# A change to a kernel

A Trainium2 kernel in raw Bass. Each change is traced through the code before it is run; then its result is given, and at the end why.

## The inputs

From the reference program:

~~~python
D_MODEL = 1024
BATCH = 1
SEQ = 256
DEPTH = 2
DA_HEADS = 4
DA_HEAD_DIM = 64
DA_WIDTH = DA_HEADS * 2 * DA_HEAD_DIM
CONV_CH = 512
CONV_WIDTH = 31
SB_HEADS = 8
SB_HEAD_DIM = 64
SB_WIDTH = SB_HEADS * SB_HEAD_DIM
N_BRANCH = 3
Q_BLOCK = 128
ROPE_THETA = 10000.0
MAX_POS_OFFSET = 1024
EPS = 1e-6
NEG_INF = -1e30
IN_SIZES = (DA_WIDTH, DA_WIDTH, DA_WIDTH, 2 * CONV_CH, SB_WIDTH, SB_WIDTH, SB_WIDTH, N_BRANCH * D_MODEL)
IN_COLS = sum(IN_SIZES)
IN_SPLITS = tuple(int(v) for v in np.cumsum(IN_SIZES)[:-1])
N_EXPERTS = 64
TOP_K = 8
N_GROUPS = 8
TOPK_GROUPS = 4
EXPERT_FF = 256
SHARED_FF = 256
ROUTED_SCALE = 2.5
EXPERT_BLOCK = 128
ROPE_THETA_2 = 500000.0
NEG = -1e30
GROUP_WIDTH = D_MODEL // 4
D_MIX = 4 * GROUP_WIDTH
MLA_HEADS = 4
MLA_NOPE = 64
MLA_ROPE = 32
MLA_QK = MLA_NOPE + MLA_ROPE
MLA_V = GROUP_WIDTH // MLA_HEADS
MLA_Q_RANK = 256
MLA_KV_RANK = 128
CONV_WIDTH_2 = 3
SG_CHUNK = 128
SG_GROUPS = 4
SG_GDIM = GROUP_WIDTH // SG_GROUPS
MOBA_HEADS = 4
def setup_inputs(seed=0):
    out = dict(first_inputs(seed))
    for name, value in second_inputs(seed + 1).items():
        if name != "x":
            out[name + "_2"] = value
    return out
def setup_inputs(seed=0):
    import zlib
    import numpy as np
    out = dict(_drawn_inputs(seed))
    spreads = {}
    factors = {'norm_mix_g': 3.433,
     'qn_g': 4.321,
     'kn_g': 6.071,
     'lam_q1': 3.756,
     'lam_k1': 5.643,
     'subln_g': 3.95,
     'b_dw': 4.658,
     'conv_ln_g': 5.285,
     'conv_ln_b': 8.0,
     'b_proj_b': 4.709,
     'mla_q_norm_g_2': 8.0,
     'mla_kv_norm_g_2': 8.0,
     'mla_q_g_2': 8.0,
     'mla_k_nope_g_2': 8.0,
     'mla_k_rope_g_2': 8.0,
     'sg_ln_g_2': 3.977,
     'sg_ln_b_2': 8.0,
     'moba_q_g_2': 8.0,
     'moba_k_g_2': 8.0}
    for name, (base, spread) in spreads.items():
        noise = np.random.default_rng([zlib.crc32(name.encode()), seed]).standard_normal(out[name].shape)
        drawn = base * np.exp(spread * noise) if base else spread * noise
        out[name] = __import__('jax').numpy.asarray(drawn.astype(out[name].dtype))
    for name, factor in factors.items():
        out[name] = (out[name] * factor).astype(out[name].dtype)
    return out
~~~

## The kernel

This version passes the check below. Parts that the changes do not touch are left out, as marked.

~~~python
from contextlib import ExitStack
import math
import numpy as np
import concourse.bass as bass
from concourse import mybir
F32 = mybir.dt.float32
I32 = mybir.dt.int32
BF16 = mybir.dt.bfloat16
F32R = mybir.dt.float32r
ALU = mybir.AluOpType
ACT = mybir.ActivationFunctionType
AX = mybir.AxisListType
# ... lines 13 to 17 left out
DEPTH = 2
# ... lines 19 to 27 left out
N_EXPERTS, N_GROUPS, TOPK_GROUPS, TOP_K, FF = 64, 8, 4, 8, 256
PER_GROUP = N_EXPERTS // N_GROUPS
ROUTED_SCALE = 2.5
PAIRS = 2
TILES = 4
SLOTS = P // TILES
RING_X = 5
FORMED = 4
def round_plan():
    rounds, at = [], 0
    for n in range(26):
        if n < 2 or (n % 2 and n > 5):
            kind = (0, 0, 1, 1)
        elif n % 2 == 0:
# ... lines 42 to 46 left out
    assert at == N_EXPERTS
# ... lines 48 to 51 left out
LAST_ROUND = [max(n for n in range(NR) if p in PLAN[n]) for p in range(N_EXPERTS)]
FIRST_COL = [min(TILES * n + j for n in range(NR) for j in range(TILES) if PLAN[n][j] == p) for p in range(N_EXPERTS)]
COLS = TILES * NR
RANK_96, RANK_64, RANK_32 = FORMED, FORMED + 2, FORMED + 2 + 32
PASSES = SEQ // SLOTS
# ... lines 57 to 80 left out
    def at(self, layer, k=1):
# ... lines 82 to 109 left out
def bank_plan(names, psum, sems, before, use=Use):
    fulls, frees = [0] * BANKS, [0] * BANKS
    places = []
    for i, name in enumerate(names):
        b = i % BANKS
        key = name[1] if use is Once else name
        key = key if isinstance(key, str) else key[0]
        places.append((name, b, fulls[b], frees[b]))
        if not key.startswith("-"):
            frees[b] += 1
            if not key.startswith("="):
                fulls[b] += 1
    full = [Signal(sems[0][b], fulls[b], before[0][b]) for b in range(BANKS)]
    free = [Signal(sems[1][b], frees[b], before[1][b]) for b in range(BANKS)]
    uses = {name: use(psum[b], full[b], free[b], kf, ke) for name, b, kf, ke in places}
    return uses, full, free
def broadcast(ap, axis, n):
    a = ap.unsqueeze(axis)
    shape = list(a.shape)
    shape[axis] = n
    return a.to_broadcast(shape)
def constants(nc, A, K, scratch, sem):
    two_pi = 2 * math.pi
    c1 = 6.28125
    c2 = float(np.float32(round((two_pi - c1) * 2 ** 21) / 2 ** 21))
    c3 = two_pi - c1 - c2
    magic = 1.5 * 2 ** 23
    pi_in = 3.1415925
    at = [0]
    def sb(*shape, dt=F32):
        n = int(np.prod(shape))
        piece = scratch[:, at[0]:at[0] + n]
        at[0] += n
        piece = piece if dt == F32 else piece.bitcast(dt)
        return piece.rearrange("p (a b) -> p a b", b=shape[1]) if len(shape) == 2 else piece
    pos_i, pos_f = sb(2, T, dt=I32), sb(2, T)
    inv = sb(N_FREQ)
    ang, turns, red, wrap = (sb(T, N_FREQ) for _ in range(4))
    c_col, c_sig = sb(KT), sb(KT)
    ramp_i, part_i, token_i = sb(SLOTS + 1, dt=I32), sb(1, dt=I32), sb(SEQ, dt=I32)
    key_i, rank_i, key_pick = sb(N_EXPERTS, dt=I32), sb(COLS, dt=I32), sb(N_EXPERTS)
    loaded, c_loaded, x_loaded = [sem(n) for n in ("loaded", "c_loaded", "x_loaded")]
    from_pool, from_dve, from_act = [sem(n) for n in ("constants_from_pool", "constants_from_dve", "constants_from_act")]
    counts_zeroed, inv_ready, masks_ready = 1, 2, 3
    c_act_ready, ang_ready = 1, 2
    c_sig_ready, tables_ready = 1, 2
    def sync_part(sp):
        sp.dma_start(c_col[:], A["c"].rearrange("o (p k) -> p (o k)", k=KT)).then_inc(c_loaded, 16)
        for w, name in enumerate(("positions", "positions_2")):
            with nc.allow_non_contiguous_dma(reason="256 positions, one per partition"):
                sp.dma_start(pos_i[:, w, :], A[name].rearrange("o (t p) -> p (o t)", p=P)).then_inc(loaded, 16)
        for t in range(T):
            sp.dma_start(K.x[:, t, :], A["x"][0, t * P:(t + 1) * P, :]).then_inc(x_loaded, 16)
    def pool_part(pool):
        nc.gpsimd.memset(K.passes_before[:], 0)
        pool.drain().then_inc(from_pool, 1)
        for (first, count, _), theta, dim in zip(ROPES, (10000.0, 500000.0, 500000.0), (64, 32, 16)):
            for i in range(count):
                value = float(np.float32(theta) ** np.float32(-2.0 * i / dim))
                last = nc.gpsimd.memset(inv[:, first + i:first + i + 1], value)
        last.then_inc(from_pool, 1)
        nc.gpsimd.memset(K.eps[:], EPS)
        nc.gpsimd.memset(K.ones[:], 1.0)
        nc.gpsimd.memset(K.mean_conv[:], 1.0 / CONV_CH)
        for m in (K.ident, K.causal_neg, K.strict_neg):
            nc.gpsimd.memset(m[:], 0.0)
        for layer in range(DEPTH):
            li = 0.8 - 0.6 * math.exp(-0.3 * layer)
            nc.gpsimd.memset(K.lam_init[:, layer:layer + 1], li)
            nc.gpsimd.memset(K.lam_rest[:, layer:layer + 1], 1.0 - li)
        nc.gpsimd.memset(K.lower8[:], 1.0)
        nc.gpsimd.memset(K.passes_before_f[:], 0.0)
        nc.gpsimd.iota(key_i[:], pattern=[[-1, N_EXPERTS]], base=0, channel_multiplier=0)
        ranks = rank_i.rearrange("p (n j) -> p n j", j=TILES)
        for j in range(TILES):
            nc.gpsimd.iota(ranks[:, 0:2, j], pattern=[[2, 2]], base=j // 2, channel_multiplier=0)
            nc.gpsimd.iota(ranks[:, 2::2, j], pattern=[[1 if j < 2 else 2, 12]], base=RANK_64 if j < 2 else RANK_32 + j - 2,
                           channel_multiplier=0)
            nc.gpsimd.iota(ranks[:, 3:6:2, j], pattern=[[1, 2]], base=RANK_96 if j < 3 else RANK_32 + 24, channel_multiplier=0)
            nc.gpsimd.iota(ranks[:, 7::2, j], pattern=[[2, 10]], base=RANK_64 + 12 + j // 2, channel_multiplier=0)
# ... lines 190 to 210 stand in the diff
        nc.gpsimd.tensor_copy(K.token_row[:], token_i[:])
# ... lines 212 to 217 stand in the diff
        nc.gpsimd.affine_select(out=K.ident[:], in_=K.ident[:], compare_op=ALU.not_equal, fill=1.0, base=0,
                                pattern=square, channel_multiplier=1)
        nc.gpsimd.affine_select(out=K.causal_neg[:], in_=K.causal_neg[:], compare_op=ALU.is_ge, fill=NEG, base=0,
                                pattern=square, channel_multiplier=1)
        nc.gpsimd.affine_select(out=K.strict_neg[:], in_=K.strict_neg[:], compare_op=ALU.is_gt, fill=NEG, base=0,
                                pattern=[[1, P]], channel_multiplier=-1)
        nc.gpsimd.affine_select(out=K.strict_01[:], in_=K.ones[:], compare_op=ALU.is_gt, fill=0.0, base=0,
                                pattern=[[1, P]], channel_multiplier=-1)
        nc.gpsimd.affine_select(out=K.tail[:], in_=K.ones[:], compare_op=ALU.is_ge, fill=0.0, base=0,
                                pattern=square, channel_multiplier=1)
        nc.gpsimd.affine_select(out=K.head[:], in_=K.ones[:], compare_op=ALU.is_ge, fill=0.0, base=0,
                                pattern=[[1, P]], channel_multiplier=-1)
        nc.gpsimd.affine_select(out=K.lower8[:], in_=K.lower8[:], compare_op=ALU.is_gt, fill=0.0, base=0,
                                pattern=[[1, N_GROUPS], [-1, N_GROUPS]], channel_multiplier=0)
        pool.drain().then_inc(from_pool, 1)
    def vector_part(dve):
        dve.wait_ge(from_act, c_sig_ready)
        nc.vector.tensor_tensor(K.c_act[:], c_col[:], c_sig[:], ALU.mult)
        dve.drain().then_inc(from_dve, 1)
        dve.wait_ge(loaded, 32)
        nc.vector.tensor_copy(pos_f[:], pos_i[:])
        dve.drain()
        dve.wait_ge(from_pool, inv_ready)
        for first, count, which in ROPES:
            for t in range(T):
                nc.vector.tensor_scalar(ang[:, t, first:first + count], inv[:, first:first + count],
                                        pos_f[:, which, t:t + 1], None, ALU.mult)
        dve.drain()
        nc.vector.tensor_scalar(turns[:], ang[:], 1.0 / two_pi, magic, ALU.mult, ALU.add)
        dve.drain()
        nc.vector.tensor_scalar(turns[:], turns[:], magic, None, ALU.subtract)
        dve.drain()
        nc.vector.scalar_tensor_tensor(red[:], turns[:], -c1, ang[:], ALU.mult, ALU.add)
        dve.drain()
        nc.vector.scalar_tensor_tensor(ang[:], turns[:], -c2, red[:], ALU.mult, ALU.add)
        dve.drain()
        nc.vector.scalar_tensor_tensor(red[:], turns[:], -c3, ang[:], ALU.mult, ALU.add)
        dve.drain()
        nc.vector.tensor_scalar(ang[:], red[:], math.pi / 2, None, ALU.add)
        dve.drain()
        nc.vector.tensor_scalar(wrap[:], ang[:], math.pi, -two_pi, ALU.is_gt, ALU.mult)
        dve.drain()
        nc.vector.tensor_tensor(ang[:], ang[:], wrap[:], ALU.add)
        nc.vector.tensor_scalar(red[:], red[:], pi_in, -pi_in, ALU.min, ALU.max)
        dve.drain()
        nc.vector.tensor_scalar(ang[:], ang[:], pi_in, -pi_in, ALU.min, ALU.max)
        dve.drain().then_inc(from_dve, 1)
        dve.wait_ge(from_pool, masks_ready)
        nc.vector.tensor_tensor(K.ident_half[:], K.ident[:, 0:64], K.ident[:, 64:P], ALU.add)
        dve.drain()
        nc.vector.tensor_tensor(key_pick[:], K.ident_half[:], K.key_row[:], ALU.mult)
        dve.drain()
        nc.vector.tensor_reduce(K.key_col[:], key_pick[:], AX.X, ALU.add)
        dve.drain()
        dve.wait_ge(from_act, tables_ready)
    def scalar_part(act):
        act.wait_ge(c_loaded, 16)
        nc.scalar.activation(c_sig[:], c_col[:], ACT.Sigmoid).then_inc(from_act, 1)
        act.wait_ge(from_dve, ang_ready)
        nc.scalar.activation(K.sin[:], red[:], ACT.Sin)
        nc.scalar.activation(K.cos[:], ang[:], ACT.Sin)
        act.drain().then_inc(from_act, 1)
        act.wait_ge(x_loaded, 16 * T)
        act.wait_ge(from_pool, masks_ready)
    def tensor_part(pe):
        pe.wait_ge(from_pool, masks_ready)
        pe.wait_ge(from_dve, c_act_ready)
    return sync_part, pool_part, vector_part, scalar_part, tensor_part
def branch_groups(i, h, t):
    return [("gt", i, h, t), ("y", i, h, t)]
MOD_STEPS = {
    "first": [("part", 0), ("part", 1), ("cols", 0), ("part", 2), ("pad", 0), ("pad", 1), ("pad", 2), ("pad", 3),
              ("part", 3), ("cols", 2)],
    "ka": [("sum", 4), ("sum", 5)], "half": [("cols", 6)], "aT": [("cols", 8)],
    "merged": [("sum", 10), ("sum", 11)],
}
DVE_CHUNKS = range(4, 12)
MOD_NEXT = {"wo": [("part", 12), ("part", 13)], "turned": [("part", 14), ("cols", 12)],
            "rt": [("part", 15), ("cols", 14)]}
def mod_steps(place, layer):
    if place == "first" and layer > 0:
# ... lines 299 to 307 left out
def _groups_1(layer):
    return (
        [("xT", 0, g) for g in range(4)] + mod_groups("first", layer)
# ... lines 311 to 334 left out
def chunks_1(layer):
    first, following = layer == 0, layer + 1 < DEPTH
# ... lines 337 to 343 left out
    return (
        mod_chunks(*range(MOD_FIRST if first else 0)) + plain("ug", "ua") + mod_chunks(4, 5) + plain("qc", "kc", "qa")
# ... lines 346 to 358 left out
def first_block(nc, A, K):
    ds = bass.ds
    with ExitStack() as ctx:
# ... lines 362 to 374 left out
        rt_bias = sb("rt_bias", [P, N_EXPERTS])
# ... lines 376 to 385 left out
        w_rt = part(KT, N_EXPERTS)
# ... lines 387 to 389 left out
        score, biased, rest = (part(T, N_EXPERTS) for _ in range(3))
        top = part(T, N_GROUPS, 8)
        g_cmp, g_eq = (part(T, N_GROUPS, N_GROUPS) for _ in range(2))
        chosen = part(T, 2, N_EXPERTS)
# ... lines 394 to 413 left out
        qk_t = sb("qk_t", [P, 2, DA_HEADS, SEQ])
# ... lines 415 to 436 left out
        place_64 = sb("place_64", [P, T, 2, N_EXPERTS])
# ... lines 438 to 445 left out
        key_row, key_cmp = (sb(n, [P, N_EXPERTS]) for n in ("key_row", "key_cmp"))
# ... lines 447 to 498 left out
        uses_of_slot = [len(range(s, N_EXPERTS, RING_X)) for s in range(RING_X)]
# ... lines 500 to 559 left out
        def counter(eng, number):
            starts = {}
            def at(per_pass, k):
                if per_pass not in starts:
                    starts[per_pass] = eng.snap(number * per_pass)
                return starts[per_pass] + k
            return at
# ... lines 567 to 569 left out
        def _(sp):
# ... lines 571 to 592 left out
            def load_other_params(one):
                for i, name in enumerate(("qn_g", "kn_g")):
                    load(gain_qk[:, i, :], A[name][one].to_broadcast([P, DA_HD]), other_params)
                for i, name in enumerate(("lam_q1", "lam_k1", "lam_q2", "lam_k2")):
                    load(lam4[:, i, :], A[name][one].to_broadcast([P, DA_HD]), other_params)
                load(subln[:], A["subln_g"][one].to_broadcast([P, 2 * DA_HD]), other_params)
                load(w_rt, A["w_router"][one].rearrange("a (p k) n -> p (a k) n", k=KT), other_params)
                load(rt_bias[:], A["b_router"][one].to_broadcast([P, N_EXPERTS]), other_params)
            def last_use(s):
                return max(p for p in range(N_EXPERTS) if p % RING_X == s)
            for l in range(DEPTH):
                one = ds(l, 1)
                if l > 0:
                    earlier = counter(sp, passes_before(sp, l - 1) + more_passes(sp, l - 1))
                for name, s, before, reader in loads[l]:
                    if before is None and l > 0:
                        sp.wait_ge(h_done, earlier(NR, LAST_ROUND[last_use(s)] + 1))
                    elif before is not None and before[0] == "mod_dve":
                        sp.wait_ge(dve_parts.sem, dve_parts.at(l, before[1] - DVE_CHUNKS[0] + 1))
                    elif before is not None:
                        sp.wait_ge(B[l][before].full, B[l][before].full_at(l))
                    slot = K.slots[s]
                    key = name[0] if isinstance(name, tuple) else name
                    if key == "mod":
                        of_layer, c = l + name[1] // MOD_CHUNKS, name[1] % MOD_CHUNKS
                        src = A["w_mod"][ds(of_layer, 1), :, c * CHUNK:(c + 1) * CHUNK].rearrange("a (p k) n -> p (a k) n", k=KT)
                    elif key in ("gt", "ug", "ua", "qa", "ka", "qc", "kc", "va", "vc"):
                        col = COLS_1[key] + (name[1] * D + name[2] * CHUNK if key == "gt" else 0)
                        src = A["w_in"][ds(l, 1), :, col:col + CHUNK].rearrange("a (p k) n -> p (a k) n", k=KT)
                    elif key == "p":
                        slot = slot.rearrange("p k n -> p (k n)").rearrange("p (k n) -> p k n", n=D)
                        src = A[("w_proj_a", "w_proj_b", "w_proj_c")[name[1]]][ds(l, 1)].rearrange(
                            "a (k p) n -> p (a k) n", p=P)
                    elif key == "wo":
                        src = A["w_out"][ds(l, 1), :, name[1] * CHUNK:(name[1] + 1) * CHUNK].rearrange(
                            "a (k p) n -> p (a k) n", p=P)
                    if key == "shared":
                        for i, w in enumerate(("ws1", "ws3")):
                            sp.dma_start(slot[:, 4 * i:4 * i + 4, :].rearrange("p k n -> p (k n)"),
                                         A[w][ds(l, 1)].rearrange("a (p k) n -> p (a k n)", k=KT))\
                                .then_inc(filled[s].sem, 16)
                    elif key == "qa":
                        for half in (slice(P // 2, P), slice(0, P // 2)):
                            sp.dma_start(slot[half], src[half]).then_inc(filled[s].sem, 16)
                    else:
                        sp.dma_start(slot, src).then_inc(filled[s].sem, 16)
                    if name == ("wo", 1):
                        sp.wait_ge(B[l]["y", 0, 1, 1].full, B[l]["y", 0, 1, 1].full_at(l))
                        sp.dma_start(shared_w2.rearrange("p f n -> p (f n)"),
                                     A["ws2"][one].rearrange("a (p f) n -> p (a f n)", f=2)).then_inc(shared2_filled.sem, 16)
                    if name == ("mod", MOD_FIRST - 1):
                        load_mod_params(one)
                    if name == "ua" and l == 0:
                        load_conv_params(one)
                    if name == "kc":
                        load_other_params(one)
                    if name == ("mod", MOD_FIRST):
                        sp.wait_ge(x_out.sem, x_out.at(l, 0))
                        sp.sem_inc(wait_carrier, 1)
                        for i, part in enumerate(MOD_ROW_PARTS):
                            sp.dma_start(gates[i], A["b_mod"][one, part * D:(part + 1) * D].to_broadcast([P, D]))\
                                .then_inc(gate_loaded.sem, 16)
                for e in range(FORMED):
                    before = loads[l][len(loads[l]) - RING + e][3]
                    if before is None:
                        sp.wait_ge(sh_h_done.sem, sh_h_done.at(l, T))
                    elif before[0] == "mod_dve":
                        sp.wait_ge(dve_parts.sem, dve_parts.at(l, before[1] - DVE_CHUNKS[0] + 1))
                    else:
                        sp.wait_ge(B[l][before].full, B[l][before].full_at(l))
                    expert13(l, e, e)
                sp.wait_ge(B[l]["y", 2, 1, 1].full, B[l]["y", 2, 1, 1].full_at(l))
                expert2(l, 0, 0)
                expert2(l, 1, 1)
                sp.wait_ge(B[l]["wo", 1, 1].full, B[l]["wo", 1, 1].full_at(l))
                expert2(l, 2, 2)
                sp.wait_ge(sh_h_done.sem, sh_h_done.at(l, T))
                expert2(l, 3, 3)
                if l + 1 < DEPTH:
                    load_mod_params(ds(l + 1, 1))
                    load_conv_params(ds(l + 1, 1))
                sp.wait_ge(table_ready.sem, table_ready.at(l))
                sp.sem_inc(wait_carrier, 1)
# ... lines 676 to 682 stand in the diff
                        if p >= RING_X:
                            sp.wait_ge(h_done, at(NR, LAST_ROUND[p - RING_X] + 1))
# ... lines 685 to 703 stand in the diff
                        for e in range(FORMED):
                            sp.wait_ge(h_done, before(NR, LAST_ROUND[last_use(e)] + 1))
                            expert13(l, e, e)
                            sp.wait_ge(o_done, before(2 * NR, 2 * LAST_ROUND[last_use(e)] + 2))
# ... lines 708 to 714 stand in the diff
                sp.wait_ge(h_done, earlier(NR, LAST_ROUND[last_use(s)] + 1))
                load_chunk_2(sp, A, K, 0, CHUNKS_2[s][0], s)
        @block.gpsimd
        def _(pool):
            const_pool(pool)
            for l in range(DEPTH):
                pool.wait_ge(shared2_filled.sem, shared2_filled.at(l, 16))
                pool.wait_ge(gate_ready.sem, gate_ready.at(l))
                nc.gpsimd.tensor_tensor(shared_w2, shared_w2, broadcast(gates[1], 1, 2), ALU.mult)
                pool.drain().then_inc(shared2_gated.sem, 1)
                pool.wait_ge(xn_ready[1].sem, xn_ready[1].at(l, T))
                pool.sem_inc(wait_carrier, 1)
                by_k = K.xn[:].rearrange("p t (q k) -> p t k q", k=KT)
                for t in range(T):
                    nc.gpsimd.tensor_copy(xn_high[:, t], by_k[:, t])
                pool.drain()
                for t, low in enumerate((xn_low_0, xn_low_1)):
                    nc.gpsimd.tensor_tensor(low[:], by_k[:, t], xn_high[:, t].bitcast(F32), ALU.subtract)
                pool.drain().then_inc(parts_ready.sem, 1)
        @block.tensor
        def _(pe):
            def begin(name, l):
                pe.wait_ge(B[l][name].free, B[l][name].free_at(l))
                return B[l][name].tile
            def chunk(name, l):
                pe.wait_ge(C[l][name].filled, C[l][name].filled_at(l))
                return C[l][name].tile
            def rows(name, l, w, t, stationary, cols=CHUNK):
                bank = begin(name, l)
                for k in range(KT):
                    mm = nc.tensor.matmul(bank[:, 0:cols], stationary[:, k, t * P:(t + 1) * P], w[:, k, 0:cols],
                                          start=(k == 0), stop=(k == KT - 1))
                mm.then_inc(B[l][name].full, 1)
            def wait_ht(i, l, k):
                if k % 2 == 0:
                    half, engine = divmod(k // 2, 2)
                    pe.wait_ge(ht_by[i][engine].sem, ht_by[i][engine].at(l, half + 1))
            def columns(name, l, w, i, first=False):
                bank = begin(name, l)
                for j in range(2):
                    c = 2 * i + j
                    for k in range(KT):
                        if first and c == 0:
                            wait_ht(0, l, k)
                        mm = nc.tensor.matmul(bank[:, j * SEQ:(j + 1) * SEQ], w[:, k, c * P:(c + 1) * P], K.h_t[:, k, :],
                                              start=(k == 0), stop=(k == KT - 1))
                mm.then_inc(B[l][name].full, 1)
            def norm_turn(i, l):
                for t in range(T):
                    pe.wait_ge(xn_ready[i].sem, xn_ready[i].at(l, t + 1))
                    for g in range(4):
                        bank = begin(("xT", i, g), l) if t == 0 else B[l]["xT", i, g].tile
                        for j in range(2):
                            mm = nc.tensor.transpose(bank[:, j * SEQ + t * P:j * SEQ + (t + 1) * P],
                                                     K.xn[:, t, 2 * g + j::KT], K.ident[:])
                        if t == T - 1:
                            mm.then_inc(B[l]["xT", i, g].full, 1)
            for b in range(BANKS):
                pe.sem_inc(free[b].sem, 1)
            const_tensor(pe)
            for l in range(DEPTH):
                def mod(place):
                    for what, c in mod_steps(place, l):
                        if what == "pad":
                            continue
                        w = chunk(("mod", c), l) if what == "part" else None
                        bank = begin(("mod_" + what, c), l)
                        if what == "part":
                            for j in range(KT // MOD_GROUPS):
                                for g in range(MOD_GROUPS):
                                    k = g * (KT // MOD_GROUPS) + j
                                    mm = nc.tensor.matmul(bank[g * MOD_ROWS:(g + 1) * MOD_ROWS, :],
                                                          K.c_act[:, k:k + 1].to_broadcast([P, MOD_ROWS]), w[:, k, :],
                                                          start=(j == 0), stop=(j == KT // MOD_GROUPS - 1), skip_group_check=True)
                        elif what == "sum":
                            pe.wait_ge(dve_parts.sem, dve_parts.at(l, c - DVE_CHUNKS[0] + 1))
                            mm = nc.tensor.matmul(bank[:], K.ones[:], mod_part[c], start=True, stop=True)
                        else:
                            for half in range(2):
                                own = slice(64 * half, 64 * half + 64)
# ... lines 795 to 831 left out
                mod("first")
                def by_columns(name, first=False):
                    w = chunk(name, l)
                    for i in range(2):
                        columns((name, i), l, w, i, first)
                by_columns("ug", first=True)
# ... lines 838 to 996 left out
                for t in range(T):
                    mm = nc.tensor.matmul(bank[:, t * N_EXPERTS:(t + 1) * N_EXPERTS], rt_halves[:, t * P:(t + 1) * P], K.ident_half[:],
# ... lines 999 to 1018 left out
                nc.tensor.matmul(o_bank[:, 0:N_EXPERTS], K.strict_01[:], chosen[:, 0, 0, :], start=True, stop=True)
                nc.tensor.matmul(o_bank[:, N_EXPERTS:2 * N_EXPERTS], K.strict_01[:], chosen[:, 1, 0, :], start=True, stop=False)
                nc.tensor.matmul(o_bank[:, N_EXPERTS:2 * N_EXPERTS], K.ones[:], chosen[:, 0, 0, :], start=False, stop=True)
                for t in range(T):
                    nc.tensor.matmul(o_bank[:, at_row:at_row + N_EXPERTS], K.ones[:], chosen[:, t, 0, :], start=(t == 0), stop=(t == T - 1))
# ... lines 1024 to 1038 left out
                e64, second64 = slice(0, N_EXPERTS), slice(N_EXPERTS, P)
# ... lines 1040 to 1048 left out
                nc.tensor.matmul(o_bank[:, 0:COLS], K.part[e64, 0:1].to_broadcast([N_EXPERTS, P]), to_col[e64, :], start=True,
# ... lines 1050 to 1059 left out
                number, passes = passes_before(pe, l), pass_count(pe, l)
                def one_pass(at):
# ... lines 1062 to 1093 left out
                    def first_product(n):
# ... lines 1095 to 1098 left out
                        for k in range(KT):
                            if i == 0 and k in (4, 6):
                                pe.wait_ge(x_ready, quarter(it, k // 2))
                            for j, p in enumerate(PLAN[n]):
                                own = slice(j * SLOTS, (j + 1) * SLOTS)
# ... lines 1104 to 1114 left out
                    def second_product(n):
# ... lines 1116 to 1119 left out
                        for h in range(2):
                            for f in range(2):
                                for j, p in enumerate(PLAN[n]):
                                    own = slice(j * SLOTS, (j + 1) * SLOTS)
# ... lines 1124 to 1148 left out
                    for n in range(NR):
# ... lines 1150 to 1153 left out
                        elif it > 0:
# ... lines 1155 to 1179 left out
                        elif following and i > 0:
# ... lines 1181 to 1183 left out
                with pe.Fori(0, passes) as again:
                    one_pass(counter(pe, number + again))
        @block.scalar
        def _(act):
# ... lines 1188 to 1217 left out
            for l in range(DEPTH):
# ... lines 1219 to 1330 left out
                nc.scalar.activation(score[:], bank[:, 0:T * N_EXPERTS].rearrange("p (t n) -> p t n", t=T), ACT.Sigmoid)\
# ... lines 1332 to 1341 left out
                number, passes = passes_before(act, l), pass_count(act, l)
# ... lines 1343 to 1373 left out
                with act.Fori(0, passes) as again:
                    one_pass(counter(act, number + again))
        @block.vector
        def _(dve):
# ... lines 1378 to 1398 left out
            for l in range(DEPTH):
# ... lines 1400 to 1692 left out
                v.scalar_tensor_tensor(place_64[:, :, 0, :], o_bank[:, 0:T * N_EXPERTS].rearrange("p (t e) -> p t e", t=T),
                                       1.0, chosen[:, :, 0, :], ALU.add, ALU.mult)
                v.scalar_tensor_tensor(key_row[:], o_bank[:, at_row:at_row + N_EXPERTS], float(N_EXPERTS), K.key_row[:], ALU.mult, ALU.add)
                v.scalar_tensor_tensor(key_col[:], o_bank[:, at_count:at_count + 1], float(N_EXPERTS), K.key_col[:], ALU.mult, ALU.add)
# ... lines 1697 to 1706 left out
                v.tensor_scalar(over[:], K.pass_slots[:], n_tiles[:], count[:], ALU.mult, ALU.is_lt)
# ... lines 1708 to 1714 left out
                def one_hot(it):
                    col = slice(it * PAIRS * TILES, (it + 1) * PAIRS * TILES)
                    v.tensor_tensor(turn_hot[:].rearrange("p t (b s) -> p t b s", s=SLOTS), broadcast(col_place[:, :, col], 3, SLOTS),
                                    broadcast(broadcast(K.ramp[:, 1:1 + SLOTS], 1, PAIRS * TILES), 1, T), ALU.is_equal)
# ... lines 1719 to 1759 left out
                number, passes = passes_before(dve, l), pass_count(dve, l)
                def one_pass(at):
                    def block_x(it, q, held=False):
                        dve.wait_ge(gather_done, at(4 * TURNS, 4 * it + q + 1))
                        for u in range(2):
                            k = 2 * q + u
                            out = x_units[:, k:k + 2 * KT + 1:2 * KT, :] if held else x_units[:, k:k + KT + 1:KT, :]
# ... lines 1767 to 1774 left out
                    def slot_weights(it, first=False):
                        if not first:
                            dve.wait_ge(turned_ready, at(NR, PAIRS * it))
                        dve.wait_ge(slots_done, at(TURNS, it + 1))
                        for i in range(PAIRS):
                            at_pair = at_slot_weight + i * slot_cols
                            to = i if first else 2 * i
                            token = at_pair + TILES * PARTS
                            v.tensor_copy(slot_token[:, i:i + 1], o_bank2[:, token:token + 1])
                            for b in range(TILES):
                                own = slice(b * SLOTS, (b + 1) * SLOTS)
# ... lines 1786 to 1805 left out
                    slot_weights(0, first=True)
                    block_x(0, 2)
                    block_x(0, 3)
                    for n in range(NR):
# ... lines 1810 to 1819 left out
                        if following:
                            if i == 0 and it > 0:
                                dve.wait_ge(x_moved, at(TURNS - 1, it))
                            for q in (2 * i, 2 * i + 1):
                                block_x(it + 1, q, held=(i == 0))
# ... lines 1825 to 1832 left out
                with dve.Fori(0, passes) as again:
                    one_pass(counter(dve, number + again))
# ... lines 1835 to 1837 left out
                done = dve.snap((number + more_passes(dve, l)) * T)
# ... lines 1839 to 1859 left out
def second_block(nc, A, K, out, banks_before, slots_before):
    ds = bass.ds
    with ExitStack() as ctx:
# ... lines 1863 to 1953 left out
        def _(sp):
            sp.sem_inc(x_out.sem, T)
            sp.sem_inc(vn_ready.sem, 1)
            for l in range(DEPTH):
                for name, s, before, last in loads:
                    if before is None and l > 0:
                        sp.wait_ge(B[last].full, B[last].full_before(l))
                    elif before is not None:
# ... lines 1962 to 1988 left out
        def _(pe):
# ... lines 1990 to 1995 left out
            def rows(name, l, w, t, stationary, cols=CHUNK, first=False):
                bank = begin(name, l)
                for k in range(KT):
                    if first and k % 2 == 0:
# ... lines 2000 to 2009 left out
            for l in range(DEPTH):
                def natural(name):
                    n = next(c[2] for c in CHUNKS_2 if c[0] == name)
                    w = chunk(name, l)
                    for t in range(T):
                        rows((name, t), l, w, t, K.h_t, n, first=(name == "n0" and t == 0))
# ... lines 2016 to 2426 left out
def build(nc, A, out):
    with ExitStack() as ctx:
        K = Kept()
        def keep(name, shape, dt=F32):
            return ctx.enter_context(nc.sbuf_tensor(name, shape, dt))
        K.x = keep("x_tokens", [P, T, D])
        with nc.sbuf_tensor("xn", [P, T, D], F32) as K.xn:
            pass
        K.o_parts = keep("o_parts", [P, HALVES, D], F32R)
        K.h_t = keep("h_t", [P, KT, SEQ])
        ring = keep("weight_ring", [P, RING, KT, CHUNK])
        K.slots = [ring[:, s] for s in range(RING)]
        K.ident = keep("ident", [P, P])
        K.ident_half = keep("ident_half", [P, 64])
        K.token_row = keep("token_row", [P, SEQ], BF16)
        K.ones = keep("ones", [P, P])
        K.mean_conv = keep("mean_conv", [P, P])
        K.causal_neg = keep("causal_neg", [P, P])
        K.strict_neg = keep("strict_neg", [P, P])
        K.strict_01 = keep("strict_01", [P, P])
        K.tail = keep("tail", [P, P])
        K.head = keep("head", [P, P])
        K.lower8 = keep("lower8", [P, N_GROUPS, N_GROUPS])
        K.eps = keep("eps", [P, 1])
        K.lam_init = keep("lam_init", [P, DEPTH])
        K.lam_rest = keep("lam_rest", [P, DEPTH])
        K.sin = keep("sin", [P, T, N_FREQ])
        K.cos = keep("cos", [P, T, N_FREQ])
        K.c_act = keep("c_act", [P, KT])
        K.ramp = keep("ramp", [P, SLOTS + 1])
        K.part = keep("part", [P, 1])
        K.part_share = keep("part_share", [P, 1])
        K.pass_slots = keep("pass_slots", [P, PASSES - 1])
        K.key_row = keep("key_consts", [P, N_EXPERTS])
        K.key_col = keep("key_col_const", [P, 1])
        K.col_rank, K.col_off, K.col_cap = (keep(f"col_{n}", [P, COLS]) for n in ("rank", "off", "cap"))
        K.table = keep("expert_table", [P, COLS], I32)
        K.passes, K.more = (keep(n, [P, DEPTH], I32) for n in ("passes", "more_passes"))
        K.passes_before = keep("passes_before", [P, DEPTH + 1], I32)
        K.passes_before_f = keep("passes_before_f", [P, DEPTH + 1])
        psum = ctx.enter_context(nc.psum_tensor("banks", [P, BANKS, 512], F32))
        K.psum = [psum[:, b] for b in range(BANKS)]
        K.bank_full, K.bank_free = ([ctx.enter_context(nc.semaphore(f"bank{b}_{what}")) for b in range(BANKS)]
                                    for what in ("full", "free"))
        K.slot_filled = [ctx.enter_context(nc.semaphore(f"slot{s}_filled")) for s in range(RING)]
# ... lines 2472 to 2493 left out
~~~

## The check

Each version is built for the chip and then run in the instruction-level simulator with its race detector on. The run must end, and the outputs must be finite and agree with the reference within bounds. A version can fail by a data race, a semaphore race, a deadlock, NaN or inf, wrong values, a read of memory that it has not written, or a refusal by the build. The simulator fills memory that was never written with NaN and refuses most reads of bytes that still belong to an earlier tile.

## Change 1, to the kernel above

~~~diff
--- before.py
+++ after.py
@@ -190,21 +190,21 @@
         off = K.col_off.rearrange("p (n j) -> p n j", j=TILES)
         cap = K.col_cap.rearrange("p (n j) -> p n j", j=TILES)
         nc.gpsimd.memset(off[:, :, 0::2], 0.0)
-        nc.gpsimd.memset(off[:, :, 1::2], float(SLOTS))
-        nc.gpsimd.memset(cap, 2.0 * SLOTS)
+        nc.gpsimd.memset(off[:, :, 1::2], 16.0)
+        nc.gpsimd.memset(cap, 32.0)
         pool.drain()
         nc.gpsimd.memset(off[:, 2::2, 3], 0.0)
-        nc.gpsimd.memset(off[:, 3:6:2, 2], 2.0 * SLOTS)
+        nc.gpsimd.memset(off[:, 3:6:2, 2], 32.0)
         nc.gpsimd.memset(off[:, 3:6:2, 3], 0.0)
-        nc.gpsimd.memset(cap[:, 2::2, 2:4], float(SLOTS))
-        nc.gpsimd.memset(cap[:, 3:6:2, 0:3], 3.0 * SLOTS)
-        nc.gpsimd.memset(cap[:, 3:6:2, 3], float(SLOTS))
+        nc.gpsimd.memset(cap[:, 2::2, 2:4], 16.0)
+        nc.gpsimd.memset(cap[:, 3:6:2, 0:3], 48.0)
+        nc.gpsimd.memset(cap[:, 3:6:2, 3], 16.0)
         nc.gpsimd.iota(ramp_i[:], pattern=[[1, SLOTS + 1]], base=0, channel_multiplier=0)
         nc.gpsimd.iota(part_i[:], pattern=[[0, 1]], base=0, channel_multiplier=1)
         nc.gpsimd.iota(token_i[:], pattern=[[1, SEQ]], base=1, channel_multiplier=0)
         nc.gpsimd.memset(K.part_share[:], 1.0 / MOD_ROWS)
         for r in range(1, PASSES):
-            nc.gpsimd.memset(K.pass_slots[:, r - 1:r], float(r * SLOTS))
+            nc.gpsimd.memset(K.pass_slots[:, r - 1:r], float(r * 16))
         pool.drain()
         nc.gpsimd.tensor_copy(K.ramp[:], ramp_i[:])
         nc.gpsimd.tensor_copy(K.part[:], part_i[:])
@@ -212,6 +212,7 @@
         nc.gpsimd.tensor_copy(K.col_rank[:], rank_i[:])
         nc.gpsimd.tensor_copy(K.key_row[:], key_i[:])
         pool.drain()
+        nc.gpsimd.memset(K.ramp[:, 17:], -1000.0)
         for e in range(FORMED):
             nc.gpsimd.memset(K.key_row[:, e:e + 1], float((FORMED - e) * 2 ** 15 - e))
         square = [[-1, P]]
@@ -676,7 +677,7 @@
                 more = more_passes(sp, l)
                 def expert_of(p):
                     return sp.value_load(K.table[0:1, FIRST_COL[p]:FIRST_COL[p] + 1], min_val=0, max_val=N_EXPERTS - 1)
-                def load_rest(at, first):
+                def load_rest(at):
                     held = None
                     for p in range(FORMED, N_EXPERTS):
                         e = expert_of(p)
@@ -685,19 +686,19 @@
                             sp.sem_inc(wait_carrier, 1)
                         expert13(l, e, p % RING_X)
                         if held is not None:
-                            load_second(at, held, p - 1, first)
+                            load_second(at, held, p - 1)
                         held = e
-                    load_second(at, held, N_EXPERTS - 1, first)
-                def load_second(at, e, p, first):
+                    load_second(at, held, N_EXPERTS - 1)
+                def load_second(at, e, p):
                     if p >= RING_X:
                         sp.wait_ge(o_done, at(2 * NR, 2 * LAST_ROUND[p - RING_X] + 2))
                         sp.sem_inc(wait_carrier, 1)
-                    elif first:
+                    else:
                         sp.wait_ge(sh_done, at(T, T))
                         sp.sem_inc(wait_carrier, 1)
                     expert2(l, e, p % RING_X)
                 number = passes_before(sp, l)
-                load_rest(counter(sp, number), True)
+                load_rest(counter(sp, number))
                 with sp.If(more > 0):
                     with sp.Fori(0, more) as again:
                         before, at = counter(sp, number + again), counter(sp, number + again + 1)
@@ -708,7 +709,7 @@
                             expert2(l, e, e)
                         sp.wait_ge(o_done, before(2 * NR, 2 * LAST_ROUND[last_use(FORMED)] + 2))
                         sp.sem_inc(wait_carrier, 1)
-                        load_rest(at, False)
+                        load_rest(at)
                     sp.sem_inc(wait_carrier, 1)
             earlier = counter(sp, passes_before(sp, DEPTH - 1) + more_passes(sp, DEPTH - 1))
             for s in range(RING):
~~~

### Trace

1. The diff in order.
   - `off`, `cap` memsets: literals 16, 32 and 48 replace 1, 2 and 3 times `SLOTS` in `K.col_off` and `K.col_cap`.
   - `K.pass_slots[:, r - 1:r]`: `r * 16` replaces `r * SLOTS`.
   - A new Pool memset writes -1000 to `K.ramp[:, 17:]`.
   - `load_rest` and `load_second` lose `first`. The `elif first:` guarding `sp.wait_ge(sh_done, at(T, T))` becomes `else:`.
   - Both calls of `load_rest` lose the flag, including the one inside `sp.Fori(0, more)`.

2. Constants. P = 128 and `TILES = 4` give `SLOTS` = 32, and SEQ = 256 gives `PASSES` = 8. The old values were 32, 64 and 96; all are halved. The first memsets of `off` and `cap` cover whole planes, and a `pool.drain()` stands before the overriding slices, so overlapping Pool writes stay ordered. The dtype is fp32 and the values are exact. Every column of `off` and `cap` has a writer as before.

3. The ramp. `ramp_i` is an iota of 33 values, 0 to 32, copied into `K.ramp` after one drain. The next `pool.drain()` stands directly before the new memset, so the copy has landed. `K.ramp` has shape [P, 33], so `17:` is 16 columns, in bounds, in SBUF, legal for Pool. Its neighbours write `K.key_row` and the masks, which are other tensors. The last `pool.drain().then_inc(from_pool, 1)` gives `masks_ready`, and DVE waits `dve.wait_ge(from_pool, masks_ready)` before leaving the constants. No race opens here.

4. What the ramp does in `one_hot`. It reads `K.ramp[:, 1:1 + SLOTS]`: entries 1 to 32. Entries 1 to 16 keep values 1 to 16; entries 17 to 32 hold -1000. Could a place match -1000? The lines that form `col_place` are left out. By the printed lines each tile takes at most 16 tokens in a pass, and the upper 16 rows of a tile stay empty. This agrees with offsets 0, 16 and 32 and capacities 16, 32 and 48.

5. Number of passes. `v.tensor_scalar(over[:], K.pass_slots[:], n_tiles[:], count[:], ALU.mult, ALU.is_lt)` asks whether `r * 16 * n_tiles < count` for r = 1 to 7. Eight passes serve 128 tokens on a one-tile expert, 256 on two tiles, 384 on three. There are 256 * 8 = 2048 assignments over 64 experts, a mean of 32. A one-tile expert with 17 tokens already needs a second pass. The plan gives the lower ranks one-tile columns. With a mean of 32 and skewed gains, counts above 16 at one-tile ranks, or above 32 or 48 at the top ranks, are practically sure. So `more` becomes at least 1, and `with sp.If(more > 0)` is really entered. Capacity over all passes does not look short, since a rank that has only one tile cannot hold a very large share of the 2048.

6. The SP loader, first pass. `RING_X = 5`, `FORMED = 4`. `load_rest` runs p = 4 to 63. For p = 4, `expert13(l, e, 4)` has no `h_done` wait because 4 < 5. For p = 5, after its `expert13`, `load_second(at, held, 4)` takes the `else` branch and waits `sh_done` at `number * T + T`. For p = 5 to 63 it waits `o_done` at `2 * NR` per pass. The first pass matches the former code with `first=True`. At layer 0, `number` is 0 and the target is 2.

7. The SP loader, second pass, `again` = 0. `before` counts from `number`, `at` from `number + 1`. The four formed experts are loaded after `h_done` and `o_done` of the earlier pass, then slot 4's last second product is waited for: `before(2 * NR, 2 * LAST_ROUND[last_use(FORMED)] + 2)`. That wait alone frees slot 4's second half for p = 4. Formerly p = 4 then loaded with no more waits. Now it waits `sh_done` at `(number + 1) * T + T`, which at layer 0 is 4.

8. Who raises `sh_done` from 2 to 4? The shared weights are fetched once per layer: `ws2` after `("wo", 1)`, gated by Pool once per layer in `shared2_gated`. The old flag tied the `sh_done` wait to the first pass only, which fits a `shared_w2` whose bytes give way to expert 4's second matrix; the line that places `shared_w2` is left out. A second shared product in pass two would then read an expert's matrix, so a genuine increment of `sh_done` per later pass has no printed source.

9. The counter-suspicion: the first-pass target is `number * T + T`, and `number` counts all earlier passes, so by layer 1 `sh_done` must have been raised by T for every pass of layer 0. Is that raise inside the pass or after it? PE's loop body is `one_pass(counter(pe, number + again))`, and `@block.scalar` follows it at once, so PE adds nothing after its loop. DVE does have lines after its loop, with `done = dve.snap((number + more_passes(dve, l)) * T)`, a value that counts T per pass. The increments themselves are left out. If the raise lies early in each PE pass, the new wait is met; if the missing counts are made up after the passes, it is not.

10. Consequence in the second case. SP stands in order at `sh_done >= 4` and never issues `expert2` for p = 4. The second product of the round using p = 4 waits for that slot's fill, the pass does not end, and no later raise arrives: a cycle of SP and PE. The Trainium skill's page on debugging hangs names an unsatisfiable semaphore wait as a usual cause.

11. Other places. The removed flag takes no wait away; it only adds one, so no access loses its order. `pool.drain()` counts and `from_pool` values are unchanged. `at` with key T is snapped on SP like the other counters, so it is a legal wait value. Shapes do not grow.

12. Weighing. The slot halving is consistent and turns the later passes on; that code is live only through this change. The riskiest item is the added `sh_done` wait at T more in each later pass, for a product whose weights are loaded and gated once per layer. The deciding increment is left out, so it stays open whether later passes raise the count in time. The forecast leans to SP waiting for ever in the second pass, with a pass nearly as likely.

Verdict before the run: it deadlocks (chance of passing: 45 in 100).

### Result

The version passed the check.

## Why change 1 passed

A near version failed with a data race:

~~~text
RaceCondition: Single-core race (core 0)
WRITE(qk_t) without proper synchronization with prior op READ(qk_t) which is PE instruction #2848, but this WRITE is only synchronized with PE instructions through #2843. The current op is SDMA packets on HWDGE queue of SP (qSPDynamicHW) engines 0,1,2,3,4,5,6,7,8,9,10,11,12,13,14,15 (#285 on engine 0).
Prior Instruction I-7096 :  PE Matmult out=[dt.float32@banks_set:[[4096, 128], [1, 512]]] in=[dt.float32@qk_t_set:[[2048, 128], [1, 512]], dt.float32@act_t_set+256:[[512, 128], [1, 128]]] start_tensor_calc=False stop_tensor_calc=True tile_size=(128, 128) tile_position=(0, 0) 
[cut]
~~~

From that version to this one:

~~~diff
--- before.py
+++ after.py
@@ -678,5 +678,5 @@
                 def expert_of(p):
                     return sp.value_load(K.table[0:1, FIRST_COL[p]:FIRST_COL[p] + 1], min_val=0, max_val=N_EXPERTS - 1)
-                def load_rest(at, first):
+                def load_rest(at):
                     held = None
                     for p in range(FORMED, N_EXPERTS):
@@ -687,17 +687,17 @@
                         expert13(l, e, p % RING_X)
                         if held is not None:
-                            load_second(at, held, p - 1, first)
+                            load_second(at, held, p - 1)
                         held = e
-                    load_second(at, held, N_EXPERTS - 1, first)
-                def load_second(at, e, p, first):
+                    load_second(at, held, N_EXPERTS - 1)
+                def load_second(at, e, p):
                     if p >= RING_X:
                         sp.wait_ge(o_done, at(2 * NR, 2 * LAST_ROUND[p - RING_X] + 2))
                         sp.sem_inc(wait_carrier, 1)
-                    elif first:
+                    else:
                         sp.wait_ge(sh_done, at(T, T))
                         sp.sem_inc(wait_carrier, 1)
                     expert2(l, e, p % RING_X)
                 number = passes_before(sp, l)
-                load_rest(counter(sp, number), True)
+                load_rest(counter(sp, number))
                 with sp.If(more > 0):
                     with sp.Fori(0, more) as again:
@@ -710,5 +710,5 @@
                         sp.wait_ge(o_done, before(2 * NR, 2 * LAST_ROUND[last_use(FORMED)] + 2))
                         sp.sem_inc(wait_carrier, 1)
-                        load_rest(at, False)
+                        load_rest(at)
                     sp.sem_inc(wait_carrier, 1)
             earlier = counter(sp, passes_before(sp, DEPTH - 1) + more_passes(sp, DEPTH - 1))
~~~

The riskiest place is position p = 4 in a later pass. It is the only position that reaches the branch beside `if p >= RING_X:` in `load_second`, since `FORMED = 4` and `RING_X = 5`. There the change turns `elif first:` into `else:`, so `sp.wait_ge(sh_done, at(T, T))` now stands before `expert2` in every pass.

The near version passed `load_rest(at, False)` in the extra passes, which skipped that wait. Its message reports an SP DMA WRITE of `qk_t` against PE #2848 reading `qk_t`, with PE synchronised only through #2843. The reader streams 512 columns with a full 128-column stationary operand, whereas expert tiles are `SLOTS` = 32 wide. So it is likely the shared expert's second product, and `qk_t` likely the home of slot 4's second matrix. The `o_done` wait on `before` covers nothing of the current pass. The `h_done` wait for p = 5 also stands before this load, and by the message neither reaches the racing read, likely the shared product of the current pass.

The new wait's target counts passes: `starts[per_pass] + k` gives 2 and then 4 at layer 0. The finished run shows `sh_done` gets there. The rule, from the code and the message: overwriting a reused buffer must follow the last reader of what it overwrites, here a reader of this pass. In the kernel before the change the same lines passed; likely no extra pass was entered with 32 slots (not run here).

On a chip. No chip run of this version is shown, and a pass in the simulator leaves that open.

The trace in hindsight. Steps 8 and 10 tipped the forecast to a hang. Step 8 argued against a raise of `sh_done` in later passes because the shared weights load once per layer; loading frequency says nothing about how often PE runs the product.

The printed contrast shows that the count goes by passes, though not where in a pass it rises. A per-layer signal is written `sh_h_done.at(l, T)`, while `sh_done` is awaited through `at(T, T)` from `counter(sp, number)`, which multiplies by the pass number. Step 9 saw this and also that PE has nothing after `pe.Fori(0, passes)`, yet left the question open.

Step 7 is false in saying that the `o_done` wait "alone frees slot 4's second half": the message shows a PE read of `qk_t` which that wait does not cover. Its next claim, that p = 4 formerly "loaded with no more waits", is false too: `load_rest` calls `load_second` for p = 4 only after p = 5's `h_done` wait of the same pass. Step 11 noted only that a wait was added, not that it closes a race. Step 5's "practically sure" was an estimate; the near version's race supports extra passes being entered, as only there do the two versions differ.

To carry over. When a change makes extra passes of a loop live, check that every load into a reused buffer waits for the last readers of what it overwrites, that pass's own readers included where the pass reads the buffer before the load. Read from the target's form, per pass or per layer, how often the semaphore is meant to rise.
